# A change to a kernel

A Trainium2 kernel in Tile. Each change is traced through the code before it is run; then its result is given, and at the end why.

## The inputs

From the reference program:

~~~python
D_MODEL = 1024
BATCH = 1
SEQ = 2048
DEPTH = 1
DEC_BATCH = 8
DEC_SEQ = 1
PAST_LEN = 512
PAGE_SIZE = 128
HEAD_DIM_A = 64
N_HEADS_A = 6
D_A = N_HEADS_A * HEAD_DIM_A
D_B = D_MODEL - D_A
N_HEADS_B = 4
HEAD_DIM_B = D_B // N_HEADS_B
DILATED_BRANCHES = ((128, 1), (512, 4), (2048, 16))
WINDOW_MAX = 2048
N_BUCKETS = 32
REL_MAX_DIST = 2048
CONV_W = 4
MLSTM_CHUNK = 128
D_FF = 4 * D_MODEL
N_GATES = 2 * N_HEADS_B
D_IN = 3 * D_A + 2 * D_B + N_GATES
SPLITS = [D_A, 2 * D_A, 3 * D_A, 3 * D_A + D_B, 3 * D_A + 2 * D_B]
EPS = 1e-6
NEG = -1e30
kernel_name = "hybrid_dilated_attn_mlstm_decode_step"
_first_inputs = setup_inputs
_narrow_inputs = setup_inputs
~~~

The reference program's inputs, by name, type and shape:

~~~text
x_prompt: float32 [1, 2048, 1024]
x_sample: float32 [8, 1, 1024]
cache_win_k: float32 [1, 8, 512, 6, 64]
cache_win_v: float32 [1, 8, 512, 6, 64]
state_conv: float32 [1, 8, 3, 640]
state_C: float32 [1, 8, 4, 160, 160]
state_n: float32 [1, 8, 4, 160]
state_m: float32 [1, 8, 4]
rel_bias: float32 [32, 6]
norm1_g: float32 [1, 1024]
w_in: float32 [1, 1024, 2440]
gate_bias: float32 [1, 8]
conv_w: float32 [1, 4, 640]
conv_b: float32 [1, 640]
wq_head: float32 [1, 4, 160, 160]
wk_head: float32 [1, 4, 160, 160]
attn_out_g: float32 [1, 384]
mh_norm_g: float32 [1, 640]
skip: float32 [1, 640]
w_out: float32 [1, 1024, 1024]
norm2_g: float32 [1, 1024]
w_ff1: float32 [1, 1024, 4096]
w_ff2: float32 [1, 4096, 1024]
final_g: float32 [1024]
~~~

## The kernel

This version passes the check below. Parts that the changes do not touch are left out, as marked.

~~~python
import math
from contextlib import ExitStack
import numpy as np
import concourse.bass as bass
import concourse.tile as tile
from concourse import mybir
from concourse.masks import make_identity
F32 = mybir.dt.float32
F32R = mybir.dt.float32r
BF16 = mybir.dt.bfloat16
AF = mybir.ActivationFunctionType
OP = mybir.AluOpType
AX = mybir.AxisListType
P = 128
D = 1024
S = 2048
NB = 8
T = S + NB
KD = 8
NT = 16
DA = 384
DB = 640
H = 4
E = 160
HA = 6
HD = 64
# ... lines 27 to 30 left out
VW = HA * (HD + 1)
# ... lines 32 to 52 left out
def body(tc, I, O):
    nc = tc.nc
    pinned = [False]
    class Pin:
        def __init__(self, eng):
            self.eng = eng
# ... lines 59 to 72 left out
    def pool(es, name, bufs=1, side="left", space=None):
        kw = dict(space=space) if space is not None else dict(side=side)
        return es.enter_context(tc.tile_pool(name=name, bufs=bufs, reuse_waits="tile", **kw))
    es = scope()
    consts = pool(es, "consts")
    small = pool(es, "small", 3)
    dram = es.enter_context(tc.tile_pool(name="dram", bufs=1, space=bass.MemoryType.DRAM))
# ... lines 80 to 83 left out
    q_d = [dram.tile([DA, S], F32, name=f"q{x}_d") for x in "hl"]
    k_d = [dram.tile([DA, S], F32, name=f"k{x}_d") for x in "hl"]
    v_d = dram.tile([HA, S, HD + 1], F32, name="v_d")
    xbT_d = dram.tile([DB, S], F32, name="xbT_d")
    cT_d = dram.tile([DB, S], F32, name="cT_d")
    G1_d = dram.tile([DB, S], F32, name="G1_d")
    G2_d = dram.tile([DB, S], F32, name="G2_d")
    oB_d = dram.tile([DB, S], F32, name="oB_d")
    R_d = [dram.tile([S, RW], F32, name=f"R{b}_d") for b in range(3)]
# ... lines 93 to 95 left out
    tr_d = dram.tile([3, P, HA * 384], F32, name="tr_d")
    qs_d = dram.tile([NB, DA], F32, name="qs_d")
    ks_d = dram.tile([NB, DA], F32, name="ks_d")
    vs_d = dram.tile([NB, VW], F32, name="vs_d")
    x2_d = dram.tile([T, D], F32, name="x2_d")
    h2_d = [dram.tile([D, n], F32, name=f"h2{i}_d") for i, n in enumerate((1024, 1032))]
# ... lines 102 to 106 left out
    osT = [consts.tile([P, KD, NB], F32R, name=f"osT{i}") for i in range(2)]
# ... lines 108 to 112 left out
    mprev = consts.tile([P, NT + 1, H], F32, name="mprev")
    mbig = consts.tile([P, P], F32, name="mbig")
    pcol = consts.tile([P, 5, 31], F32, name="pcol")
# ... lines 116 to 121 stand in the diff
        return rsqrt(v, n, 1)
    def rsqrt(v, n, w):
        l = small.tile([P, w], F32, name=f"rs_l{w}")
        act.activation(l[:n], v[:n], AF.Ln)
        y = small.tile([P, w], F32, name=f"rs_y{w}")
        act.activation(y[:n], l[:n], AF.Exp, scale=-0.5)
        a = small.tile([P, w], F32, name=f"rs_a{w}")
# ... lines 129 to 134 left out
        o = small.tile([P, w], F32, name=f"rs_o{w}")
        vec.tensor_tensor(o[:n], y[:n], a[:n], op=OP.mult)
        return o
    def split(hi, lo, src, eng=None):
        last_hi[0] = act.activation(hi, src, AF.Copy)
        last_lo[0] = (eng or vec).tensor_tensor(lo, src, hi.bitcast(F32), op=OP.subtract)
# ... lines 141 to 144 left out
    def norm_x(jk, xt, n, g):
        ss = small.tile([P, 1], F32, name="ss")
        act.activation(jk[:n], xt[:n], AF.Square, accum_out=ss[:n])
        r = rms_rstd(ss[:n], n, D)
        vec.scalar_tensor_tensor(xt[:n], xt[:n], r[:n], g[:n], op0=OP.mult, op1=OP.mult)
    def move_x(psp, xt, n, pieces):
        for i in range(2):
            pt = psp.tile([P, 4, P], F32, name="ptp", tag="t")
            for k in range(4):
                pe.transpose(pt[:, k, :n], xt[:n, (4 * i + k) * P:(4 * i + k + 1) * P], ident[:n, :n])
            for hi, lo, c0, a, b in pieces:
                kk = slice(4 * i, 4 * i + 4)
                split(hi[:, kk, c0:c0 + b - a], lo[:, kk, c0:c0 + b - a], pt[:, :, a:b])
    def wm_prep(pool, psp, MT, wq_n, wk_n):
        wT = {}
        for name, nat in (("wq_head", wq_n), ("wk_head", wk_n)):
            w = I[name][0]
# ... lines 162 to 231 left out
    def setup_gates(wp, ps):
# ... lines 233 to 254 left out
        pt = ps.tile([W, P], F32, name="ptp", tag="t")
# ... lines 256 to 260 left out
        pt = ps.tile([P, W], F32, name="ptp", tag="t")
# ... lines 262 to 264 left out
        pt = ps.tile([P, W], F32, name="ptp", tag="t")
        pe.matmul(pt, sel, fl(cmT), start=True, stop=True)
# ... lines 267 to 281 left out
        act.activation(emt, emt, AF.Exp, scale=-1.0)
# ... lines 283 to 288 left out
        for src, dst in ((Mt, MtT_d), (ws, wsT_d)):
            pt = ps.tile([W, P], F32, name="ptp", tag="t")
            pe.transpose(pt, fl(src), ident)
            sT = wp.tile([W, P], F32, name="sT", bufs=2)
            vec.tensor_copy(sT, pt)
            nc.sync.dma_start(dst, sT)
        nc.sync.dma_start(O["p_m"][0], mprev[0:1, NT])
    def logsig(wp, out, f, n, shape):
        ab = wp.tile(shape, F32, name="ls_ab")
        vec.scalar_tensor_tensor(ab[:n], f, -1.0, f, op0=OP.mult, op1=OP.max)
        act.activation(ab[:n], ab[:n], AF.Exp, scale=-1.0)
        act.activation(ab[:n], ab[:n], AF.Ln, bias=1.0)
        vec.scalar_tensor_tensor(out[:n], f, 0.0, ab[:n], op0=OP.min, op1=OP.subtract)
    def merge(wk, Rs, n, ga):
        M = HD + 1
        mn = wk.tile([P, HA, 1], F32, name="mn")
        vec.tensor_tensor(mn, Rs[0][:, :, M:], Rs[1][:, :, M:], op=OP.min)
        vec.tensor_tensor(mn, mn, Rs[2][:, :, M:], op=OP.min)
        d = wk.tile([P, 3, HA, 1], F32, name="dw")
# ... lines 308 to 310 left out
        sh = [P, HA, M]
# ... lines 312 to 317 left out
        rd = wk.tile([P, HA, 1], F32, name="rd")
        vec.reciprocal(rd, acc[:, :, HD:])
        o = wk.tile([P, DA], F32, name="o", bufs=1)
        ov = o.rearrange("p (h e) -> p h e", e=HD)
        vec.tensor_tensor(ov, acc[:, :, :HD], rd.to_broadcast([P, HA, HD]), op=OP.mult)
        ss = small.tile([P, 1], F32, name="ss")
        act.activation(Rs[1][:, :, :HD], ov, AF.Square, accum_out=ss)
# ... lines 325 to 330 stand in the diff
        yield
        pT = wk.tile([P, H, 256], F32, name="ppT")
        for h0 in (0, 2):
# ... lines 334 to 339 left out
            for i in range(2):
                act.activation(pT[:, h0 + i], pq[i], AF.Copy)
# ... lines 342 to 347 left out
        for h in range(H):
            rs = slice(32 * h, 32 * h + 32)
            act.activation(pz[rs, h], pq[rs], AF.Copy)
        yield cp, pT, pz
    def chunk(wk, ps, c, pair, St, v1):
# ... lines 353 to 355 left out
        ts = slice(t0, t0 + P)
        xb = wk.tile([P, 5, P], F32, name="xbc")
# ... lines 358 to 364 stand in the diff
                          MtT_d[H * c:H * c + H].rearrange("h t -> (h t)").partition_broadcast(P))
        gp.tensor_tensor(Mb, Mb, mbig[:, None, :].to_broadcast([P, H, P]), op=OP.add)
        Em = wk.tile([P, H, P], F32, name="Em")
# ... lines 368 to 374 stand in the diff
        psA = ps.tile([P, H, P], F32, name="psA", tag="s", bufs=2)
        for h in range(H):
# ... lines 377 to 381 left out
        for src, dst, kind in ((xb, v1, 0), (cp, None, 1)):
            pt = ps.tile([P, 4, P], F32, name="pt", tag="t")
            for j in range(4):
                pe.transpose(pt[:, j], src[:, j] if kind == 0 else src[:, j, cs], ident)
            p4 = ps.tile([P, P], F32, name="pt", tag="t")
            pe.transpose(p4, src[:, 4] if kind == 0 else src[:, 4, cs], ident)
            p4v = p4.rearrange("p (h e) -> p h e", e=32)
            if kind == 0:
                act.activation(v1[:, :, 0:P], pt, AF.Copy)
                act.activation(v1[:, :, P:E], p4v, AF.Copy)
# ... lines 392 to 396 left out
        if c:
            wb = wk.tile([P, H, P], F32, name="wb", bufs=1)
            gp.tensor_tensor(wb, wr, pT[:, :, cs], op=OP.mult)
            wz = wk.tile([P, H, P], F32, name="wz", bufs=1)
            gp.tensor_tensor(wz, wr, pz[:, :, cs], op=OP.mult)
# ... lines 402 to 412 left out
        for j, uu, dd in parts:
            if c:
                vec.scalar_tensor_tensor(Sn[:, j], So[:, j], dd, uu, op0=OP.mult, op1=OP.add)
# ... lines 416 to 418 left out
        ss = wk.tile([P, H], F32, name="hss")
        den = wk.tile([P, H], F32, name="hden")
        jk = wk.tile([P, E], BF16, name="hjk", bufs=1)
        nus = wk.tile([P, H, E + 1], F32, name="nus", bufs=1)
        for i in range(2):
# ... lines 424 to 430 left out
            act.activation(nus[:, 2 * i:2 * i + 2], nu, AF.Copy)
        vec.tensor_tensor(den, nus[:, :, E], emt[:, c], op=OP.max)
        vec.scalar_tensor_tensor(den, nus[:, :, E], -1.0, den, op0=OP.mult, op1=OP.max)
        for h in range(H):
            act.activation(jk, nus[:, h, :E], AF.Square, accum_out=ss[:, h:h + 1])
# ... lines 436 to 438 left out
        vec.tensor_tensor(ss, ss, rd, op=OP.mult)
        vec.tensor_tensor(ss, ss, rd, op=OP.mult)
        vec.tensor_scalar(ss, ss, 1.0 / E, EPS, op0=OP.mult, op1=OP.add)
        r = rsqrt(ss, P, H)
# ... lines 443 to 449 left out
        pt = ps.tile([P, 4, P], F32, name="pt", tag="t")
        for j in range(4):
            pe.transpose(pt[:, j], hb[:, j], ident)
        p4 = ps.tile([P, P], F32, name="pt", tag="t")
        pe.transpose(p4, hb[:, 4], ident)
# ... lines 455 to 461 stand in the diff
            for v0, v1_, tag in ((0, P, "n"), (P, E + 1, "n")):
                n = v1_ - v0
                pc = ps.tile([P, E], F32, name="pc", tag="n", bufs=2)
                pe.matmul(pc[:n], S_[:, h, v0:v1_], wk_n[:, h], start=True, stop=False)
                pe.matmul(pc[:n], S_[rs, 4, v0:v1_], wk_n[rs, 4], start=False, stop=True)
                cb = wk.tile([P, E], F32, name="cb")
                act.activation(cb[:n], pc[:n], AF.Copy, scale=ISE)
                m = min(n, E - v0)
                nc.sync.dma_start(O["p_C"][0, 0, h, v0:v0 + m], cb[:m])
                if n > m:
                    nc.sync.dma_start(O["p_n"][0, 0, h:h + 1], cb[m:m + 1])
    def sample_attn(ps, psm):
        sA = scope()
        sp = pool(sA, "spa", 2, "right")
        nb48 = sp.tile([48, 3, 384], F32, name="nb48", bufs=1)
        nc.sync.dma_start(nb48, tb_d.rearrange("b h y -> h b y"))
        kc = I["cache_win_k"][0].rearrange("b t h e -> b t (h e)")
        vc = I["cache_win_v"][0].rearrange("b t h e -> b t (h e)")
        W0 = 512
        sc = [sp.tile([P, NB, HA], F32, name=f"sc{i}", bufs=1) for i in range(2)]
        def loads(b, src, new):
            x = sp.tile([P, DA], F32, name="kx", bufs=4)
            nc.sync.dma_start(x, src[b, W0 - P:])
            y = sp.tile([97, DA], F32, name="ky", bufs=4)
            nc.sync.dma_start(y[1:97], src[b, 0:W0 - P:4])
            if new is ks_d:
                nc.sync.dma_start(y[0:1], ks_d[b:b + 1])
            else:
                nc.sync.dma_start(y[0:1].rearrange("p (h e) -> p h e", e=HD),
                                    vs_d[b:b + 1].rearrange("p (h e) -> p h e", e=HD + 1)[:, :, :HD])
            return x, y
        def k_loads(b):
            qb = sp.tile([P, DA], F32, name="qbr", tag="qbr")
            nc.sync.dma_start(qb, qs_d[b].partition_broadcast(P))
            return loads(b, kc, ks_d), qb
        nxt = k_loads(0)
        pend = []
        def reduce_k():
            for i, b, t_, n in pend.pop(0):
                vec.tensor_reduce(sc[i][:n, b], t_[:n].rearrange("p (h e) -> p h e", e=HD), axis=AX.X, op=OP.add)
# ... lines 502 to 517 left out
        pt = ps.tile([48, 225], F32, name="pt", tag="t")
# ... lines 519 to 537 left out
        pt = ps.tile([P, 2, 48], F32, name="pt", tag="t")
# ... lines 539 to 555 left out
        for i in range(2):
            hs = slice(HD * i, HD * i + HD)
            vec.tensor_copy(oT[hs], po[hs, :, i::2].rearrange("p b j -> p j b"))
        yield
        pt = ps.tile([NB, 3, P], F32, name="pt", tag="t")
# ... lines 561 to 563 left out
        ss = sp.tile([NB, 1], F32, name="sss", bufs=1)
        jk = sp.tile([NB, DA], BF16, name="sjk", bufs=1)
        act.activation(jk, acc, AF.Square, accum_out=ss)
# ... lines 567 to 570 left out
        pt = ps.tile([P, 3, NB], F32, name="pt", tag="t")
# ... lines 572 to 576 left out
    def cache_copies():
        for src, dst in (("cache_win_k", "s_k"), ("cache_win_v", "s_v")):
            sv = I[src][0].rearrange("b t h e -> b t (h e)")
            ov = O[dst][0].rearrange("b t h e -> b t (h e)")
            for b in range(NB):
                for r in range(0, 512, 128):
                    r1 = min(r + 128, 511)
# ... lines 584 to 589 left out
    def sample_mlstm(ps, wq_n, wk_n):
# ... lines 591 to 597 left out
        for wn, dd, scl in ((wq_n, qm_d, 1.0), (wk_n, km_d, ISE)):
# ... lines 599 to 607 left out
        pt = ps.tile([NB, 4, P], F32, name="pt", tag="t")
        for j in range(4):
            pe.transpose(pt[:, j], xb_s[:, j], ident)
        p4 = ps.tile([NB, 4, 32], F32, name="pt", tag="t")
# ... lines 612 to 645 left out
        jk = sp.tile([P, E], F32, name="jkm", tag="tm")
        dt_ = sp.tile([P, 4], F32, name="dotm", bufs=1)
        vec.tensor_tensor(jk, qP, kP, op=OP.mult)
        vec.tensor_reduce(dt_[:, 0:1], jk, axis=AX.X, op=OP.add)
        vec.tensor_tensor(jk, qP, nP, op=OP.mult)
# ... lines 651 to 706 left out
        pt = ps.tile([P, 5, NB], F32, name="pt", tag="t")
        for j in range(5):
            pe.transpose(pt[:, j], hp[:, j], ident[:NB, :NB])
        ob = sp.tile([P, 5, NB], F32, name="obs", bufs=1)
        vec.tensor_tensor(ob, G2_s, pt, op=OP.mult)
# ... lines 712 to 715 left out
    BLK = [(0, 344), (344, 340), (684, 340), (1024, 344), (1368, 344), (1712, 344)]
# ... lines 717 to 724 left out
    def norm_and_v():
# ... lines 726 to 729 left out
        g1 = p1.tile([P, D], F32, name="g1", bufs=1)
        gb = p1.tile([P, 8], F32, name="gb", bufs=1)
        vts = [p1.tile([P, HA, HD + 1], F32, name=f"vt{i}", bufs=1) for i in range(2)]
        xts = [p1.tile([P, D], F32, name="xt", bufs=3) for _ in range(3)]
        jks = [p1.tile([P, D], BF16, name=f"jk{i}", bufs=1) for i in range(2)]
# ... lines 735 to 738 left out
        def load_x(t):
            xt = xts[t]
            nc.sync.dma_start(xt, I["x_prompt"][0, t * P:(t + 1) * P, :])
# ... lines 742 to 748 left out
        nc.scalar.dma_start(g1, I["norm1_g"][0].partition_broadcast(P))
# ... lines 750 to 755 left out
        nc.scalar.dma_start(gb, I["gate_bias"][0].partition_broadcast(P))
        for vt in vts:
            gp.memset(vt[:, :, HD:], 1.0)
        for r0, src in ((0, I["state_conv"][0].rearrange("b i c -> (b i) c")), (24, I["conv_w"][0]),
                        (28, I["conv_b"]), (29, I["skip"]), (30, I["mh_norm_g"])):
            n = src.shape[0]
            sv = src.rearrange("r (h c) -> r h c", c=E)
            nc.gpsimd.dma_start(prow[r0:r0 + n, :4 * P].rearrange("r (h c) -> r h c", c=P), sv[:, :, :P])
            nc.gpsimd.dma_start(prow[r0:r0 + n, 4 * P:].rearrange("r (h c) -> r h c", c=32), sv[:, :, P:])
        def get_x(t):
# ... lines 766 to 768 left out
            xt = p1.tile([P, D], F32, name="xt", bufs=3)
            nc.sync.dma_start(xt[:n], I["x_prompt"][0, t * P:t * P + P, :] if t < NT else I["x_sample"][:, 0, :])
            return xt
        def norm(t):
            if t > NT:
                return None
            xt = get_x(t)
            norm_x(jks[t % 2], xt, P if t < NT else NB, g1)
            return xt
        def where(t):
            return (P if t < NT else NB,) + tuple(XT[min(t // 8, 1)]) + (t * P - 1024 * min(t // 8, 1),)
# ... lines 780 to 785 stand in the diff
        move(0, first)
        split_wv(1)
# ... lines 788 to 790 left out
        sraw.close()
        for t in range(NT + 1):
            n, xh, xl, cc = where(t)
            c0 = t * P
# ... lines 795 to 800 left out
                move(t + 1, ahead)
                ahead = norm(t + 2)
# ... lines 803 to 816 stand in the diff
        vec.tensor_copy(pcol, pp)
        for cols, f in (((24, 29), 0.5), ((29, 31), 0.5)):
            vec.tensor_scalar(pcol[:, :, cols[0]:cols[1]], pcol[:, :, cols[0]:cols[1]], f, None, op0=OP.mult)
        s1.close()
# ... lines 821 to 825 left out
    def load_w(col, rem=False, q=nc.sync, pl=None):
        n = 3 if pl is None else 1
        pl = pl or wp
        wh = pl.tile([P, KD, P], F32R, name="wh", bufs=n)
        wl = pl.tile([P, KD, P], F32R, name="wl", bufs=n)
        raw = pl.tile([P, KD, P], F32, name="wraw")
# ... lines 832 to 840 left out
    wp = pool(swp, "wp", 2, "right")
    def proj(psp, tag, wh, wl, bi):
        b0, n = BLK[bi]
        b0 -= 1024 * (bi // 3)
        xh, xl = XT[bi // 3]
        ps = psp.tile([P, 512], F32, name="pmm", tag=tag, bufs=4 if tag == "mm" else 2)
        for k in range(KD):
            mm3(ps[:, :n], wh[:, k], wl[:, k], xh[:, k, b0:b0 + n], xl[:, k, b0:b0 + n], k == 0, k == KD - 1)
        return ps
    def project_qk():
        s1 = scope()
        ev = pool(s1, "evq", 2, "right")
        def to_rows(which, j, bi, qb):
            b0, n = BLK[bi]
            last = bi == 5
            m = n - NB if last else n
            if which == "k":
# ... lines 858 to 861 left out
                    pe.transpose(pt[:wi, i], qb[:, i * P:i * P + wi], ident)
                kt = ev.tile([P, 3, P], F32, name="kt")
# ... lines 864 to 885 stand in the diff
                    m = n - NB if last else n
                    hi = ev.tile([P, 344], F32R, name="qhi")
                    lo = ev.tile([P, 344], F32R, name="qlo")
                    if which == "k":
                        qb = ev.tile([P, 344], F32, name="qb", bufs=3)
                        act.activation(qb[:, :n], ps[:, :n], AF.Copy)
                        split(hi[:, :n], lo[:, :n], qb[:, :n])
                    else:
                        act.activation(hi[:, :n], ps[:, :n], AF.Copy, scale=-0.125)
                        vec.scalar_tensor_tensor(lo[:, :n], ps[:, :n], -0.125, hi[:, :n].bitcast(F32),
                                                 op0=OP.mult, op1=OP.subtract)
                        if last:
# ... lines 898 to 904 stand in the diff
                    sw0.close()
                    setup_bias(pool(sset, "setb", 1, "right"), pst)
                if which == "k" and j == 1:
# ... lines 908 to 919 stand in the diff
            xw = load_w(base, rem)
            ow = load_w(base + DB, rem)
# ... lines 922 to 925 left out
            for bi in range(3 * sb, 3 * sb + 3):
                b0, n = BLK[bi]
# ... lines 928 to 938 stand in the diff
                    vec.scalar_tensor_tensor(c[:, :m], xb[:, i:i + m], wc[i], c[:, :m], op0=OP.mult, op1=OP.add)
                if last:
# ... lines 941 to 944 left out
                    vec.scalar_tensor_tensor(c[:, m:n], xb[:, 3 + m:3 + n], wc[3], c[:, m:n], op0=OP.mult, op1=OP.add)
                    vec.tensor_copy(xb_s[:, j], xb[:, 3 + m:3 + n])
                    pt = pst.tile([P, P], F32, name="ptp", tag="t")
                    pe.transpose(pt[:11], xb[:, n - 8:n + 3], ident)
                    xr = ev.tile([11, P], F32, name="xr")
# ... lines 950 to 963 stand in the diff
                g1 = ev.tile([P, 344], F32, name="g1t")
# ... lines 965 to 977 stand in the diff
            hs = slice(HD * h, HD * h + HD)
            nb = wk.tile([P, 640], F32, name="nb")
            for b, (o, w) in enumerate(NBW):
                load_bias(nb[:, o:o + w], b, h)
            Q, KH, KL = (wk.tile([P, S], F32, name=x) for x in ("Q2", "KH", "KL"))
            for dst, lo, hi in ((Q, q_d[0], q_d[1]), (KH, k_d[0], k_d[0]), (KL, k_d[1], k_d[1])):
                nc.sync.dma_start(dst[:HD], lo[hs])
                nc.sync.dma_start(dst[HD:], hi[hs])
            return nb, Q.bitcast(F32R), KH.bitcast(F32R), KL.bitcast(F32R)
        def rows(t, b, g, rs, off, w):
            st = ((rs, P * rs), (4 * rs, rs), (16 * rs, rs))[b]
            row = (512 * g, 512 * g, 4 * g)[b]
            return bass.AP(tensor=t.tensor, offset=t.offset + row * rs + off, ap=[[st[0], P], [st[1], 4], [1, w]])
        def front(hd, b, tiles):
# ... lines 992 to 996 left out
            for e, (a, w, mn, vts) in enumerate(tiles):
                for i, K in enumerate((KH, KL)):
                    if w == 256:
                        mv, out, c0 = K[:, a - P * d:a + (P - 1) * d + 1:d], s_[:, e], 0
                    elif b == 0:
                        mv, out, c0 = K[:, 0:256], s_[:, e], 0
                    else:
                        mv = K.rearrange("p (z x r) -> p z r x", x=P, r=d)[:, a // (P * d), (a - e) % d:(a - e) % d + 2]
                        out, c0 = s_[:, e].rearrange("p (r x) -> p r x", r=2), e * P
                    pe.matmul(out, Q[:, a:a + (P - 1) * d + 1:d], mv, start=i == 0, stop=i == 1)
                sm = wk.tile([P, 256], F32, name="sm", bufs=3)
                vec.tensor_tensor_reduce(sm[:, :w], s_[:, e, c0:c0 + w], nb[:, o + bw - w:o + bw], 1.0, 3e38,
                                         OP.add, OP.min, mn)
                act.activation(ex[:, e, :w], sm[:, :w], AF.Exp, bias=mn, scale=-1.0)
            return ex
        def turn(tiles, ex):
            nks = [t[1] // P for t in tiles]
            pt = ps.tile([P, 2, 2, P], F32, name="pt", tag="t")
# ... lines 1015 to 1021 left out
                for e, nk in enumerate(nks):
                    vec.tensor_copy(pT[:, e, :nk], pt[:, e, :nk])
# ... lines 1024 to 1029 stand in the diff
                nk = w // P
                for kb in range(nk):
# ... lines 1032 to 1040 stand in the diff
            if pend:
                tiles, ex, *rest = pend.pop(0)
                turned.append((tiles, turn(tiles, ex), *rest))
        for h in range(HA):
            cur = hd
            for b in (2, 1, 0):
                vprev = None
# ... lines 1048 to 1056 stand in the diff
                        for t in (i, i + 1):
                            a = (512 * g + P * t, 512 * g + t, 4 * g + t)[b]
                            prev = None
                            if b == 0:
                                prev = V[:, t - 1] if t else (vprev[:, 3] if g else None)
                            elif b == 1 and g:
                                prev = vprev[:, t]
                            tiles.append((a, P if prev is None else 256, R4[:, t, HD + 1:],
                                          [V[:, t]] if prev is None else [prev, V[:, t]]))
                        ex = front(cur, b, tiles)
                        if len(pend) == DEPTH:
                            flush()
                        pend.append((tiles, ex, i, R4, dst))
                        yield
# ... lines 1071 to 1076 stand in the diff
        for _ in range(0 if i<1 else 1 if i<4 else 2):
            next(sa_, None)
    for _ in sa_:
        pass
    sx0.close()
    spA.close()
# ... lines 1083 to 1089 left out
    sev.close()
    swp.close()
    sx1.close()
    def mlstm(wk):
# ... lines 1094 to 1097 left out
        for _ in wm_prep(pool(s1, "wm", 1, "right"), ps, MT, wq_n, wk_n):
            yield
        s1.close()
# ... lines 1101 to 1108 left out
        for c in range(NT):
            if c % 2 == 0:
                for pair in mk_pair(wk, ps, c * P, MT, pzs[(c // 2) % 2]):
                    yield
# ... lines 1113 to 1118 stand in the diff
                if i % 2:
                    next(sg, None)
                yield
# ... lines 1122 to 1127 stand in the diff
        yield
    with tc.issue_after(last_tanh[0].ins):
        act.preload_act_table_set(LNEXP)
    s1 = scope()
    def load_wout():
        wo = I["w_out"][0]
# ... lines 1134 to 1148 left out
    mls = pool(sml, "mls", 2, "right")
# ... lines 1150 to 1158 left out
    sat.close()
    pw = pool(s1, "pw", 1, "left")
    woh = pw.tile([P, KD, D], F32R, name="woh")
    wol = pw.tile([P, KD, D], F32R, name="wol")
    pod = pool(s1, "pod", 2, "left")
    def part_m(t):
# ... lines 1165 to 1167 left out
        nc.sync.dma_start(od, cm_(oB_d)[:, :, t * P:(t + 1) * P])
# ... lines 1169 to 1188 left out
        pt = psp.tile([P, 3, P], F32, name="ptp", tag="t")
# ... lines 1190 to 1194 left out
    def project_out(t, om, oa, xs, pos, mid):
# ... lines 1196 to 1198 left out
        for i, x_ in enumerate(xs):
            ds = slice(w * i, w * i + w)
            nc.sync.dma_start(x_[:n], I["x_prompt"][0, t0:t0 + P, ds] if t < NT else I["x_sample"][:, 0, ds])
        for ks, ops in (((3, 4, 5, 6, 7), om), ((0, 1, 2), oa)):
# ... lines 1203 to 1206 left out
            if ops is om:
# ... lines 1208 to 1211 left out
        for i, x_ in enumerate(xs):
            nc.sync.dma_start(x2_d[t0:t0 + n, w * i:w * i + w], x_[:n])
    def fetch(pl, t, n_=None):
        n = P if t < NT else NB
        xt = pl.tile([P, D], F32, name="xt2", bufs=n_)
        nc.sync.dma_start(xt[:n], x2_d[t * P:t * P + n])
        return xt
# ... lines 1219 to 1221 left out
    praw = pool(sraw, "praw", 3, "right")
    wo_gen = load_wout()
    o = None
    for _ in ml_:
        for _ in range(NW):
            next(wo_gen, None)
        if o is None:
# ... lines 1229 to 1231 left out
    sraw.close()
# ... lines 1233 to 1239 left out
    sml.close()
    spB.close()
# ... lines 1242 to 1247 left out
    ORDER = {1: (5, 1, 2, 3, 6, 4, 7), 2: (5, 3, 1, 2, 6, 4, 7)}
    SB = ((0, 512, 1), (1024, 516, 2))
    def phase_c(om, o):
# ... lines 1251 to 1269 stand in the diff
            hd = h2_d[sb].rearrange("(i k p) t -> i p k t", i=2, p=P)
            for i in range(2):
                pt = pst.tile([P, 4, P], F32, name="ptp", tag="t")
# ... lines 1273 to 1279 stand in the diff
        for sb in range(2):
            for c in range(2):
                for ph in (1, 2):
                    for p in ORDER[ph]:
# ... lines 1284 to 1286 left out
                        for j in range(2 if ph == 1 else 4):
                            bunits.append(dict(sb=sb, c=c, ph=ph, p=p, j=j))
                        for ds in dsets:
                            for f0 in range(0, 8, nf):
# ... lines 1291 to 1294 left out
                                steps.append(dict(sb=sb, c=c, ph=ph, p=p, ds=ds, fs=range(f0, f0 + nf), b0=base,
# ... lines 1296 to 1298 left out
        for j, u_ in enumerate(bunits):
            lag = 3 - u_["j"] if u_["ph"] == 1 else 2
            u_["es"] = max(u_["first"] - lag, bunits[j - 4]["last"] + 1 if j >= 4 else -9, bunits[j - 1].get("es", -9) if j else -9)
            u_["ss"] = u_["es"] - 1
            u_["ls"] = u_["ss"] - 1
# ... lines 1304 to 1306 left out
        nb_ = dict(ls=0, ss=0, es=0)
        gpp, spq = Pin(nc.gpsimd), Pin(nc.sync)
        late_sq = []
        def kept(d):
# ... lines 1311 to 1314 left out
            f0, c0 = P * d["fs"][0], P * d["ds"][0]
            return sum_d[d["c"], d["p"]][f0:f0 + P * nf, c0:c0 + P * nd].rearrange("(i p) d -> p i d", p=P)
        def a_load(s):
# ... lines 1318 to 1320 left out
            if d["sb"] and kept(d) is not None:
# ... lines 1322 to 1325 left out
            for (r, q), name in zip([x for x in blocks[:2] if x], ("ax", "ay")):
                x = wst.tile([P, 4 * 256], F32, name=name, bufs=3 if name == "ax" else 2)
                if d["ph"] == 1:
                    f0 = 2048 * d["c"] + 1024 * r + P * d["fs"][0]
                    src = w1[512 * q:512 * q + 512, f0:f0 + 256].rearrange("(k p) f -> p k f", p=P)
                    spq.dma_start(x.rearrange("p (k f) -> p k f", k=4), src)
                else:
                    nf, nd = len(d["fs"]), len(d["ds"])
                    f0 = 2048 * d["c"] + 1024 * q + P * d["fs"][0]
                    c0 = 512 * r + P * d["ds"][0]
                    src = w2[f0:f0 + P * nf, c0:c0 + P * nd].rearrange("(i p) d -> p i d", p=P)
# ... lines 1337 to 1358 left out
        def b_load(j):
# ... lines 1360 to 1366 left out
            for (kh, th), name in zip(blocks, names):
                nb = 2 if name == "bx" else 1
                x = wst.tile([P, 2, 516], F32, name=name, bufs=nb)[:, :, :W]
                r0 = 512 * kh + 256 * u_["j"]
# ... lines 1371 to 1409 left out
        def put(dst, src, sign, new, nb):
            if nb > 1:
                dst = dst.rearrange("p (n w) -> p n w", n=nb)
            if new:
                act.activation(dst, src, AF.Copy, scale=float(sign))
            else:
                vec.tensor_tensor(dst, dst, src, op=OP.add if sign > 0 else OP.subtract)
# ... lines 1417 to 1421 left out
        def run_step(s, pool_, acc):
# ... lines 1423 to 1435 left out
            if ph == 1:
                av = [a.rearrange("p (k f) -> p k f", k=4) for a in (ah, al)]
                bu = [bunits[d["b0"] + j]["x"] for j in range(2)]
                for i, f in enumerate(d["fs"]):
# ... lines 1440 to 1443 left out
                    for blk, sign in PROD_C[p]:
# ... lines 1445 to 1449 left out
                        put(cv, pf, sign, new, nb)
                        if (blk, p) in (((0, 1), 3), ((1, 0), 4), ((1, 1), 6), ((0, 0), 7)):
                            done.append(cv)
                    square()
                    late_sq.extend(done)
            else:
                av = [a.rearrange("p (i d) -> p i d", i=nf) for a in (ah, al)]
                for dl, dp in enumerate(d["ds"]):
# ... lines 1458 to 1461 left out
                    for i, f in enumerate(d["fs"]):
                        bh, bl = bunits[d["b0"] + f // 2]["x"]
                        bh, bl = bh[:, f % 2], bl[:, f % 2]
                        for x_, y_, a, b in ((av[0], bh, f == 0, False), (av[0], bl, False, False), (av[1], bh, False, f == 7)):
                            for n in range(nb):
                                pe.matmul(pf[:, n, :w], x_[:, i, dsl], y_[:, n * w:n * w + w], start=a, stop=b)
                    if d["fs"][-1] == 7:
                        pv = pf[:, :, :w] if nb > 1 else pf[:, 0, :w]
                        for blk, sign in PROD_C[p]:
                            new = (blk, dp) not in first
                            first[blk, dp] = True
                            put(acc[:, 4 * blk[0] + dp, blk[1] * W:blk[1] * W + W], pv, sign, new, nb)
        def half(xt, acc, base, t, i):
# ... lines 1475 to 1478 left out
            xv = xt[:n, 512 * i:512 * i + 512]
            vec.tensor_tensor(xv, xv, pt[:n].rearrange("p k d -> p (k d)"), op=OP.add)
        def final(xt, t):
            t0, n = t * P, P if t < NT else NB
            jk = stg.tile([P, D], BF16, name="jkc", bufs=1)
            ss = small.tile([P, 1], F32, name="ss")
            act.activation(jk[:n], xt[:n], AF.Square, accum_out=ss[:n])
            r = rms_rstd(ss[:n], n, D)
            vec.scalar_tensor_tensor(xt[:n], xt[:n], r[:n], fg[:n], op0=OP.mult, op1=OP.mult)
            nc.sync.dma_start(O["y_prompt"][0, t0:t0 + n] if t < NT else O["y_sample"][:, 0], xt[:n])
        moving = None
        for t in range(1, NT + 1):
            n = P if t < NT else NB
# ... lines 1492 to 1509 stand in the diff
                ahead(t - 17)
# ... lines 1511 to 1517 stand in the diff
        copies = cache_copies()
        NE = 5
        sq3 = pc.tile([P, 3, NE], F32, name="sq3")
        bg, ready = [], []
        acc = None
        for s, d in enumerate(steps):
# ... lines 1524 to 1526 left out
            if new_phase:
                if ph == 1:
                    first.clear()
                if sb == 1 and c == 0 and ph == 1:
                    sps.close()
                    psf = pool(st, "psg", 3, space=PSUM)
                if ph == 2 and c == 0:
                    first.clear()
                    acc = ap_.tile([P, KD, 1032], F32, name="acc")
# ... lines 1536 to 1549 left out
            for _ in range(3 if sb and c and ph == 2 else 1):
                if bg and (c or s % 3 == 0):
                    bg.pop(0)()
            if ph == 2:
                next(copies, None)
            if d["end"] and ph == 2 and c == 1:
                late, early = range(13, NT + 1), range(8, 13)
                if p == 7 and not sb or p == 6 and sb:
                    held = {}
                    def job(t, stop, acc=acc, base=base, held=held):
                        if t - 1 in held:
                            x_ = held.pop(t - 1)
# ... lines 1562 to 1568 left out
                elif p == 4 and sb:
                    xts = {}
                    def add(t, ks, acc=acc, base=base):
                        x_, t0, n = xts[t], t * P, len(ks)
# ... lines 1573 to 1577 left out
                        jk = stg.tile([P, D], BF16, name="jkc", bufs=1)
                        act.activation(jk[:, :P * n], xv, AF.Square, accum_out=sq3[:, n - 2 if n > 2 else ks[0] // 2, t - 8:t - 7])
                    def start(t, add=add):
                        k = t - 8
                        x_ = rp.tile([P, 2, 516], F32, name=f"R01{k}" if k < 4 else "R000")
# ... lines 1583 to 1591 left out
                elif p == 7 and sb:
# ... lines 1593 to 1604 left out
                    for t in early:
                        x_, k = xts[t], t - 8
# ... lines 1607 to 1623 left out
def kernel(**inputs):
# ... lines 1625 to 1627 left out
    arrays, I, O = {}, {}, {}
    for name in _INS + ["oh"]:
        a = np.ascontiguousarray(bucket_onehot() if name == "oh" else inputs[name])
        arrays[f"in_{name}_dram"] = a
        I[name] = nc.dram_tensor(f"in_{name}_dram", a.shape, mybir.dt.from_np(a.dtype), kind="ExternalInput").ap()
    for i, (name, shape) in enumerate(_OUTS):
        O[name] = nc.dram_tensor(f"out_{i}_dram", shape, F32, kind="ExternalOutput").ap()
# ... lines 1635 to 1638 left out
~~~

## The check

Each version is built for the chip and then run in the instruction-level simulator with its race detector on. The run must end, and the outputs must be finite and agree with the reference within bounds. A version can fail by a data race, a semaphore race, a deadlock, NaN or inf, wrong values, a read of memory that it has not written, or a refusal by the build. The simulator fills memory that was never written with NaN and refuses most reads of bytes that still belong to an earlier tile. Tile gives a tile its slot at its first write; tiles of one tag take their slots in the order in which the code first writes them, while other ready work may be reordered; a deadlock over slots is found when the kernel is built.

## Change 1, to the kernel above

~~~diff
--- before.py
+++ after.py
@@ -116,6 +116,15 @@
     halo = consts.tile([P, 5, 3], F32, name="halo")
     last_tanh, last_lo, last_hi = [None], [None], [None]
     cm_ = lambda d: d.rearrange("(j p) t -> p j t", p=P)
+    class Stores:
+        def __init__(self):
+            self.held = []
+        def put(self, dst, src):
+            self.held.append((dst, src))
+        def go(self):
+            for dst, src in self.held:
+                nc.sync.dma_start(dst, src)
+            self.held = []
     def rms_rstd(ss, n, dim):
         v = small.tile([P, 1], F32, name="rs_v")
         vec.tensor_scalar(v[:n], ss, 1.0 / dim, EPS, op0=OP.mult, op1=OP.add)
@@ -325,6 +334,7 @@
         r = rms_rstd(ss, P, DA)
         vec.scalar_tensor_tensor(o, o, r, ga, op0=OP.mult, op1=OP.mult)
         return o
+    obs = Stores()
     def mk_pair(wk, ps, t0, MT, pz):
         cp = wk.tile([P, 5, 256], F32, name="cp")
         nc.sync.dma_start(cp, cT_d.rearrange("(j p) t -> p j t", p=P)[:, :, t0:t0 + 256])
@@ -358,7 +368,7 @@
         nc.sync.dma_start(xb, cm_(xbT_d)[:, :, ts])
         G1 = wk.tile([P, 5, P], F32, name="G1c")
         nc.sync.dma_start(G1, cm_(G1_d)[:, :, ts])
-        G2 = wk.tile([P, 5, P], F32, name="G2c")
+        G2 = wk.tile([P, 5, P], F32, name="G2c", bufs=3)
         nc.sync.dma_start(G2, cm_(G2_d)[:, :, ts])
         Mb = wk.tile([P, H, P], F32, name="Mb")
         nc.sync.dma_start(Mb.rearrange("p h t -> p (h t)"),
@@ -368,7 +378,7 @@
         for h in range(H):
             act.activation(Em[:, h], Mb[:, h], AF.Exp, bias=u[:, c, h:h + 1], scale=-1.0)
         if c:
-            wr = wk.tile([P, H, P], F32, name="wr", bufs=1)
+            wr = wk.tile([P, H, P], F32, name="wr")
             nc.sync.dma_start(wr.rearrange("p h t -> p (h t)"),
                               wsT_d[H * c:H * c + H].rearrange("h t -> (h t)").partition_broadcast(P))
         yield
@@ -455,7 +465,7 @@
         vec.tensor_tensor(G2[:, 0:4], G2[:, 0:4], pt, op=OP.mult)
         vec.tensor_tensor(G2[:, 4], G2[:, 4], p4, op=OP.mult)
         gp.tensor_tensor(G2, G2, G1, op=OP.add)
-        nc.sync.dma_start(cm_(oB_d)[:, :, ts], G2)
+        obs.put(cm_(oB_d)[:, :, ts], G2)
     def final_state(wk, ps, S_, wk_n):
         for h in range(H):
             rs = slice(32 * h, 32 * h + 32)
@@ -780,6 +790,7 @@
         def move(t, xt):
             n, xh, xl, cc = where(t)
             move_x(pst, xt, n, [(xh, xl, cc, 0, n)])
+        vst = Stores()
         pinned[0] = True
         first = norm(0)
         split_wv(0)
@@ -803,14 +814,16 @@
             pv = psm.tile([P, 512], F32, name="pmm", tag="mm")
             for k in range(KD):
                 mm3(pv[:n, :392], xh[:, k, cc:cc + n], xl[:, k, cc:cc + n], wvh[:, k], wvl[:, k], k == 0, k == KD - 1)
+            vst.go()
             vt = vts[t % 2]
             act.activation(vt[:n, :, :HD], pv[:n, :DA].rearrange("p (h e) -> p h e", e=HD), AF.Copy)
             vec.tensor_tensor(gat[:n, t], pv[:n, DA:392], gb[:n], op=OP.add)
             if t < NT:
-                nc.sync.dma_start(v_d[:, c0:c0 + P].rearrange("h p e -> p h e"), vt)
-                nc.sync.dma_start(O["p_v"][0, 0, c0:c0 + P], vt[:, :, :HD])
+                vst.put(v_d[:, c0:c0 + P].rearrange("h p e -> p h e"), vt)
+                vst.put(O["p_v"][0, 0, c0:c0 + P], vt[:, :, :HD])
             else:
-                nc.sync.dma_start(vs_d, vt[:NB].rearrange("p h e -> p (h e)"))
+                vst.put(vs_d, vt[:NB].rearrange("p h e -> p (h e)"))
+        vst.go()
         pp = pst.tile([P, 5, 31], F32, name="ptp", tag="t")
         for j in range(5):
             pe.transpose(pp[:, j], prow[:, j * P:(j + 1) * P], ident[:31, :31])
@@ -864,22 +877,24 @@
                 act.activation(kt[:, :2], pt[:, :2], AF.Copy)
                 act.activation(kt[:w, 2], pt[:w, 2], AF.Copy)
                 ko = O["p_k"][0, 0].rearrange("t h e -> t (h e)")[:, j * P:(j + 1) * P]
-                nc.sync.dma_start(ko[b0:b0 + 2 * P].rearrange("(i p) c -> p i c", p=P), kt[:, :2])
-                nc.sync.dma_start(ko[b0 + 2 * P:b0 + m], kt[:w, 2])
+                qst.put(ko[b0:b0 + 2 * P].rearrange("(i p) c -> p i c", p=P), kt[:, :2])
+                qst.put(ko[b0 + 2 * P:b0 + m], kt[:w, 2])
             if last:
                 pt = pst.tile([P, P], F32, name="ptp", tag="t")
                 pe.transpose(pt[:NB], qb[:, m:n], ident)
                 st_ = ev.tile([NB, P], F32, name="qs8")
                 vec.tensor_copy(st_, pt[:NB])
-                nc.sync.dma_start((ks_d if which == "k" else qs_d)[:, j * P:(j + 1) * P], st_)
+                qst.put((ks_d if which == "k" else qs_d)[:, j * P:(j + 1) * P], st_)
         sset = scope()
         later = []
+        qst = Stores()
         for which, dst, off in (("k", k_d, DA), ("q", q_d, 0)):
             for j in range(3):
                 wh, wl = w0 if which == "k" and j == 0 else load_w(off + j * P, q=nc.gpsimd)
                 for bi in (range(6) if which == "k" else (5, 0, 1, 2, 3, 4)):
                     b0, n = BLK[bi]
                     ps = proj(psm, "mm", wh, wl, bi)
+                    qst.go()
                     if later:
                         to_rows(*later.pop())
                     last = bi == 5
@@ -898,7 +913,7 @@
                             qb = ev.tile([P, 344], F32, name="qb", bufs=3)
                             act.activation(qb[:, m:n], ps[:, m:n], AF.Copy, scale=-0.125)
                     for dd, tt in zip(dst, (hi, lo)):
-                        nc.sync.dma_start(dd[j * P:(j + 1) * P, b0:b0 + m], tt[:, :m].bitcast(F32))
+                        qst.put(dd[j * P:(j + 1) * P, b0:b0 + m], tt[:, :m].bitcast(F32))
                     if which == "k" or last:
                         later.append((which, j, bi, qb))
                 if which == "k" and j == 0:
@@ -908,12 +923,14 @@
                     sset.close()
                     setup_gates(pool(sset, "setg", 1, "right"), pst)
                 if which == "k" and j == 2:
-                    sset.close()
+                    qst.go()
+        sset.close()
         s1.close()
     project_qk()
     sev = scope()
     ev = pool(sev, "ev", 2, "right")
     def xbob(sb, psm, tag, pst):
+        xst = Stores()
         for j in (4, 0, 1, 2, 3):
             rem = j == 4
             base = 3 * DA + (0 if rem else E * j)
@@ -928,11 +945,12 @@
                 last = bi == 5
                 m = n - NB if last else n
                 p_ = proj(psm, tag, *xw, bi)
+                xst.go()
                 xb = ev.tile([P, 347], F32, name="xb")
                 vec.tensor_copy(xb[:, :3], halo[:, j])
                 act.activation(xb[:, 3:3 + n], p_[:, :n], AF.Copy)
                 vec.tensor_copy(halo[:, j], xb[:, m:m + 3])
-                nc.sync.dma_start(xbT_d[j * P:(j + 1) * P, b0:b0 + m], xb[:, 3:3 + m])
+                xst.put(xbT_d[j * P:(j + 1) * P, b0:b0 + m], xb[:, 3:3 + m])
                 c = ev.tile([P, 344], F32, name="c")
                 vec.tensor_scalar(c[:, :m], xb[:, 0:m], wc[0], cb, op0=OP.mult, op1=OP.add)
                 for i in (1, 2, 3):
@@ -950,14 +968,14 @@
                     vec.tensor_copy(xr, pt[:11])
                     for dst, r0, r1 in ((O["p_conv"][0, 0], 0, 3), (O["s_conv"][0, :, 2, :], 3, 11)):
                         if rem:
-                            nc.sync.dma_start(dst.rearrange("r (h c) -> r h c", c=E)[:, :, P:E],
+                            xst.put(dst.rearrange("r (h c) -> r h c", c=E)[:, :, P:E],
                                               xr[r0:r1].rearrange("r (h c) -> r h c", c=32))
                         else:
-                            nc.sync.dma_start(dst[:, E * j:E * j + P], xr[r0:r1])
+                            xst.put(dst[:, E * j:E * j + P], xr[r0:r1])
                 e = ev.tile([P, 344], F32, name="e")
                 act.activation(e[:, :n], c[:, :n], AF.Tanh)
                 vec.scalar_tensor_tensor(c[:, :n], e[:, :n], 1.0, c[:, :n], op0=OP.add, op1=OP.mult)
-                nc.sync.dma_start(cT_d[j * P:(j + 1) * P, b0:b0 + m], c[:, :m])
+                xst.put(cT_d[j * P:(j + 1) * P, b0:b0 + m], c[:, :m])
                 po = proj(psm, tag, *ow, bi)
                 so = ev.tile([P, 344], F32, name="so")
                 last_tanh[0] = act.activation(so[:, :n], po[:, :n], AF.Tanh, scale=0.5)
@@ -965,13 +983,14 @@
                 vec.tensor_scalar(g1[:, :n], so[:, :n], 1.0, sk, op0=OP.add, op1=OP.mult)
                 vec.tensor_tensor(g1[:, :n], g1[:, :n], c[:, :n], op=OP.mult)
                 vec.tensor_scalar(so[:, :n], so[:, :n], 1.0, mg, op0=OP.add, op1=OP.mult)
-                nc.sync.dma_start(G1_d[j * P:(j + 1) * P, b0:b0 + m], g1[:, :m])
-                nc.sync.dma_start(G2_d[j * P:(j + 1) * P, b0:b0 + m], so[:, :m])
+                xst.put(G1_d[j * P:(j + 1) * P, b0:b0 + m], g1[:, :m])
+                xst.put(G2_d[j * P:(j + 1) * P, b0:b0 + m], so[:, :m])
                 if last:
                     vec.tensor_copy(cs_s[:, j], c[:, m:n])
                     vec.tensor_copy(G1_s[:, j], g1[:, m:n])
                     vec.tensor_copy(G2_s[:, j], so[:, m:n])
                 yield
+        xst.go()
     def attention(wk):
         NBW = ((0, 256), (256, 256), (512, P))
         def load_head(h):
@@ -1024,6 +1043,7 @@
             return pT
         def weigh(tiles, pT, i, R4, dst):
             if i == 0:
+                rst.go()
                 acc_o[0] = ps.tile([P, 4, HD + 1], F32, name="po", tag="o", bufs=1)
             po = acc_o[0]
             for e, (_, w, _, vts) in enumerate(tiles):
@@ -1032,9 +1052,16 @@
                     pe.matmul(po[:, i + e], pT[:, e, kb], vts[kb], start=kb == 0, stop=kb == nk - 1)
             if i:
                 act.activation(R4[:, :, :HD + 1], po, AF.Copy)
-                nc.sync.dma_start(dst, R4)
+                rst.put(dst, R4)
         hd = load_head(0)
         pend, turned, acc_o, DEPTH = [], [], [None], 2
+        rst = Stores()
+        def load_group(h, b, g):
+            V = wk.tile([P, 4, HD + 1], F32, name="V", bufs=6)
+            nc.sync.dma_start(V, rows(v_d, b, g, HD + 1, h * S * (HD + 1), HD + 1))
+            return V
+        groups = [(h, b, g) for h in range(HA) for b in (2, 1, 0) for g in range(4)]
+        vnext = load_group(*groups.pop(0))
         def flush():
             if len(turned) == 1:
                 weigh(*turned.pop(0))
@@ -1048,9 +1075,8 @@
                 if b == 0 and h + 1 < HA:
                     hd = load_head(h + 1)
                 for g in range(4):
-                    V = wk.tile([P, 4, HD + 1], F32, name="V", bufs=4)
-                    nc.sync.dma_start(V, rows(v_d, b, g, HD + 1, h * S * (HD + 1), HD + 1))
-                    R4 = wk.tile([P, 4, HD + 2], F32, name="R4", bufs=3)
+                    V, vnext = vnext, load_group(*groups.pop(0)) if groups else None
+                    R4 = wk.tile([P, 4, HD + 2], F32, name="R4", bufs=4)
                     dst = rows(R_d[b], b, g, RW, h * (HD + 2), HD + 2)
                     for i in (0, 2):
                         tiles = []
@@ -1071,6 +1097,7 @@
                     vprev = V
         while pend or turned:
             flush()
+        rst.go()
         yield
     sa_ = sample_attn(pst, psm)
     for i, _ in enumerate(xbob(0, psm, "mm", pst)):
@@ -1113,6 +1140,8 @@
             cur = chunk(wk, ps, c, pair, St, v1[c % 2])
             for i in range(4):
                 next(cur)
+                if not i:
+                    obs.go()
                 if i and prev is not None:
                     yield
                     next(prev, None)
@@ -1122,6 +1151,7 @@
             prev = cur
         for _ in prev:
             yield
+        obs.go()
         for _ in sg:
             yield
         final_state(wk, ps, St[NT % 2], wk_n)
@@ -1251,19 +1281,24 @@
         st = scope()
         pc = pool(st, "pc", 1, "right")
         poa = pool(s1, "poa", 1, "left")
-        stg = pool(st, "stg", 2, "right")
+        stg = pool(st, "stg", 1, "right")
         wst = pool(st, "wst", 1, "right")
         shs = scope()
         hst = pool(shs, "hst", 1, "right")
+        sth = pool(shs, "sth", 3, "right")
         sps = scope()
         pst = pool(st, "psct", 2, space=PSUM)
         psf = pool(sps, "psf", 6, space=PSUM)
-        g2 = pc.tile([P, D], F32, name="g")
-        nc.sync.dma_start(g2, I["norm2_g"][0].partition_broadcast(P))
+        g2 = pc.tile([P, KD], F32, name="g2")
+        nc.sync.dma_start(g2, I["norm2_g"][0].rearrange("(k p) -> p k", p=P))
         w1 = I["w_ff1"][0]
         w2 = I["w_ff2"][0]
         def prep_norm(xt, n):
-            norm_x(stg.tile([P, D], BF16, name="jkc", bufs=1), xt, n, g2)
+            jk = stg.tile([P, D], BF16, name="jkc", bufs=1)
+            ss = small.tile([P, 1], F32, name="ss")
+            act.activation(jk[:n], xt[:n], AF.Square, accum_out=ss[:n])
+            r = rms_rstd(ss[:n], n, D)
+            act.activation(xt[:n], xt[:n], AF.Copy, scale=r[:n])
         def prep_move(xt, t, n):
             sb = min(t // 8, 1)
             c0 = t * P - SB[sb][0]
@@ -1273,7 +1308,8 @@
                 for k in range(4):
                     pe.transpose(pt[:, k, :n], xt[:n, (4 * i + k) * P:(4 * i + k + 1) * P], ident[:n, :n])
                 hs = hst.tile([P, 4, P], F32, name="hs")
-                act.activation(hs[:, :, :n], pt[:, :, :n], AF.Copy)
+                for k in range(4):
+                    act.activation(hs[:, k, :n], pt[:, k, :n], AF.Copy, scale=g2[:, 4 * i + k:4 * i + k + 1])
                 nc.sync.dma_start(hd[i, :, :, c0:c0 + n], hs[:, :, :n])
         sum_d = {(c, p): dram.tile([1024, 512], F32, name=f"sum{c}{p}_d") for c in range(2) for p in PROD_A if PROD_A[p][1]}
         steps, bunits = [], []
@@ -1492,18 +1528,16 @@
             oa = part_a(t, o, pst, poa)
             def mid():
                 nonlocal om, o
-                if moving is not None:
-                    prep_move(*moving)
                 if t < NT:
                     om, o = part_m(t + 1), merged(t + 1)
             if t == 1:
-                x_ = fetch(stg, 0)
+                x_ = fetch(sth, 0)
                 prep_norm(x_, P)
                 moving = (x_, 0, P)
-            xt = stg.tile([P, D], F32, name="xt2")
+            xt = sth.tile([P, D], F32, name="xt2")
             pos = [psf.tile([P, 1, 512], F32, name="pf1", tag="f1")[:, 0] for _ in range(2)]
             project_out(t, om, oa, [xt], pos, mid)
-            moving = None
+            prep_move(*moving)
             prep_norm(xt, n)
             moving = (xt, t, n)
             if t >= 12:
@@ -1511,7 +1545,8 @@
         prep_move(*moving)
         shs.close()
         s1.close()
-        fg = pc.tile([P, D], F32, name="g")
+        stg = pool(st, "stf", 2, "right")
+        fg = stg.tile([P, D], F32, name="g", bufs=1)
         nc.sync.dma_start(fg, I["final_g"].partition_broadcast(P))
         rp = pool(st, "rp", 1, "left")
         ap_ = pool(st, "accp", 1, "left")
~~~

### Trace

1. Inventory, in diff order.
- `Stores` holds (dst, src) pairs. `go` issues them on `nc.sync`.
- `obs = Stores()` is new. `G2c` gets bufs=3 and `wr` moves from 1 to the pool default. The `oB_d` store is deferred.
- `vst` defers the `v_d`, `p_v` and `vs_d` stores of `vts`.
- `qst` defers the `p_k`, `ks_d`/`qs_d` and `k_d`/`q_d` stores of `kt`, `qs8`, `qhi`, `qlo`. `sset.close()` moves below the loops.
- `xst` defers the five store kinds of `xbob`.
- `rst` defers the `R_d` stores. `V` gets 6 slots and is loaded a group ahead. `R4` gets 4.
- `obs.go()` is called at i == 0 and after the last chunk.
- Phase c: `g2` becomes [P, KD], applied as a per-partition scale after the transpose. Pool `sth` (3) holds `xt2`, `prep_move` follows `project_out`, and `fg` moves to pool `stf`.

2. `Stores` in general. A deferred store is traced only when `go` runs, so it sees whatever order the code has at that point. Two questions follow for each user. Is the source tile's slot wanted by a later tile before `go`? Does a `go` follow the last `put`?

3. `obs`. Chunk c's `put` comes at its end, while it is `prev` and chunk c+1 is `cur`. The next `obs.go()` follows `next(cur)` of chunk c+2, which has already loaded its `G2`. Live `G2c` tiles are then c, c+1, c+2: three, and `bufs=3` is three. For chunk 15, `for _ in prev: yield` ends it and `obs.go()` follows directly. The flush is complete, before `final_state`.

4. `vst`. Trip t=0 holds the stores of `vts[0]`. Trip t=1 calls `vst.go()` before it writes `vts[1]`, and t=2 overwrites `vts[0]` only after its stores are traced, so the write-after-read is seen. Trip t=16 puts `vs_d`, and the `vst.go()` after the loop issues it before `s1.close()`. Nothing is lost here.

5. `qst`, slots. In a trip the order is `proj`, `qst.go()`, `to_rows(*later.pop())`, then new `qhi`/`qlo`. The `go` empties the `kt`, `qs8`, `qhi`, `qlo` of the previous trip before their successors are written. Two slots per tag suffice. `qst` is bound before the first call of `to_rows`, so the closure finds it.

6. `qst`, last flush.
- In k, j=2, bi=5 is last: `qst.put(dd[...])` twice, then `if which == "k" and j == 2: qst.go()` issues them. That flush is for k only.
- In q, j runs 0, 1, 2 and bi runs 5, 0, 1, 2, 3, 4. Each trip's `go` issues the stores of the trip before.
- The last trip is j=2, bi=4: b0=1368, n=344, m=344. It puts `q_d[0][256:384, 1368:1712]` from `qhi` and `q_d[1][256:384, 1368:1712]` from `qlo`.
- What follows? `if which == "k" and j == 2` is false for q, then `sset.close()`, `s1.close()`, and `project_qk` returns. No `go` is called, and `qst` is local, so nobody else can call it.

Is a line between left out? By line numbers 898 to 912 everything from the `for dd, tt` loop to `s1.close()` is printed, and none issues the pairs. Those two DMAs do not exist in the built kernel.

7. Who reads those bytes? `load_head(h)` takes `hs = slice(64h, 64h+64)` and issues `nc.sync.dma_start(dst[:HD], lo[hs])` for `(Q, q_d[0], q_d[1])`, all 2048 columns. Heads 4 and 5 cover rows 256 to 383, so columns 1368 to 1711 of both halves of `Q` come from DRAM that nothing wrote. `q_d` is a pair of named DRAM tiles, each name used once, so no earlier tile of that tag left values. Memory never written holds NaN.

From there `pe.matmul(out, Q[...], mv, ...)` uses those columns as stationary operand, so the scores of 344 queries in heads 4 and 5 are NaN in each branch. They pass through `tensor_tensor_reduce`, `Exp` and `R_d`. `merge` then squares and sums a whole row over all heads, so those tokens' attention is NaN altogether, and x2 and `y_prompt` follow.

8. Could the build refuse first? `q_d` has writers for the rest of the tile, and a DMA read of it is an ordinary dependency. Missing stores add no cycle. Moving `sset.close()` keeps `setg` open through the q trips, with no pool opened there, and it still closes before `s1`, below which it was opened.

9. `xst`. `xst.go()` runs after the first `proj` and before the new `xb`, so all of the previous trip's `xb`, `xr`, `c`, `g1t`, `so` are flushed first. `c` is put after its last write. `xst.go()` at the generator's end runs when it is exhausted, as the printed `for` does for sb=0. The second call's loop is left out.

10. `rst`, `V`. With DEPTH 2, `front` of unit u precedes `weigh` of unit u-3. Group g's store is issued at `weigh` of unit 2g+2, that is at front unit 2g+5, in group g+2. Three `R4` are live against 4. `V` of group g is last read at `weigh` of unit 2g+3, at front 2g+6 in group g+3, with the load of g+4 issued: five live against 6. `vnext, load_group(...) if groups else None` parses as a pair whose second part is conditional. The final `rst.go()` follows the flushes, so this deferral is whole.

11. Phase c. `g2[:, 4i+k]` is the gain of feature (4i+k)·128+p, matching the transposed rows. ScalarE takes a [P, 1] scale and may read PSUM, so the operands are legal. `moving` is set at t=1 before `prep_move(*moving)`. `sth` has 3 slots for at most the moving tile and the new one. The pools `hst` and `sth` close together, before `stf` opens.

12. Weighing. The certain fault is step 6: the last q trip's hi and lo stores are held and never issued, on every schedule. Nothing examined is met earlier. The read is of unwritten DRAM that holds NaN, so NaN on the way to the outputs is the expected form; a report as an unwritten read is the nearer alternative.

Verdict before the run: it produces NaN or inf (chance of passing: 3 in 100).

### Result

The version produced NaN or inf.

~~~text
NonfiniteError: qh_d_69 has 22016 nan elements, 16.796875%
~~~

## Trying a fix

Step 6 found this fault. The message's `qh_d_69` is `q_d[0]`; 22016 is 64 rows times 344 columns, and 16.796875% is 344 of 2048, one head's read in step 7. A repair has to issue the last q stores before `qst` is lost.

~~~diff
--- before.py
+++ after.py
@@ -926,4 +926,5 @@
                     qst.go()
         sset.close()
+        qst.go()
         s1.close()
     project_qk()
~~~

The added `qst.go()` issues the last hi and lo pairs while pool `evq` is still open, so both halves of `q_d` are whole before `load_head` reads them. It adds no tile and no slot, and the list is empty after every other flush. The other holders each have a closing `go`. What remains is a fault in attention or phase c that the NaN hid; the counts of steps 10 and 11 speak against one. Chance of passing: 90 in 100.

The patched version passed the check.

The run confirms that the added `qst.go()` cures the fault, and the check finds no second one behind it; the patched version was not run on a chip. It gives up none of the deferrals. The `qst.go()` under `if which == "k" and j == 2:` stays, though the next trip's `go` would issue those pairs anyway, and `sset` still closes after the q trips, so `setg` keeps its space longer.

## Why change 1 failed

A pair given to `put` becomes a DMA only when `go` runs, and each trip's `go` issues only pairs put before it, so the last trip needs a `go` after its own puts, and here none ran. The rule comes from the code. Before the change, `nc.sync.dma_start` stood in the loop body and issued each trip's stores itself. A chip would be harmed too: without those DMAs heads 4 and 5 would use whatever DRAM held (not run).

The trace in hindsight. The verdict was right. Step 6 decided it, and step 7 followed the hole to `load_head`. Recounted, these hold: rows 256 to 383, columns 1368 to 1711, 344 queries, three live `G2c`, three `R4` and five `V`. The message settles step 12's doubt in favour of NaN over a refused read of unwritten memory. It names the DRAM tensor, which `load_head` reads by DMA, so the check stopped before the spread through the scores and `merge` in step 7 could be seen. Step 9's statement about the second `xbob` call rests on left-out lines, as it says. The patched version keeps the other deferrals unchanged, so together they pass in the simulator; no run tested one of them alone.

To carry over. When stores are held and issued one loop trip later, check that on every path a flush runs after the last pass's puts, as one placed after the outermost loop does; a flush placed under a condition that the last pass of that loop does not meet leaves that pass's last stores unissued.
